# A change to a kernel

A Trainium2 kernel in Tile. Each change is traced through the code before it is run; then its result is given, and at the end why.

## The inputs

From the reference program:

~~~python
D_MODEL = 1024
BATCH = 1
SEQ = 1024
DEPTH = 1
ROPE_THETA = 10000.0
RMS_EPS = 1e-6
NEG_INF = -1e30
MLA_HEADS = 8
MLA_Q_RANK = 256
MLA_KV_RANK = 128
MLA_NOPE_DIM = 64
MLA_ROPE_DIM = 32
MLA_V_DIM = 64
MLA_QK_DIM = MLA_NOPE_DIM + MLA_ROPE_DIM
MLA_WIDTH = MLA_HEADS * MLA_V_DIM
Q_BLOCK = 128
DIL_CONFIGS = ((128, 1), (512, 4), (2048, 16))
DIL_GROUPS = len(DIL_CONFIGS)
DIL_HEADS_PER_GROUP = 8
DIL_HEAD_DIM = 64
DIL_HEADS = DIL_GROUPS * DIL_HEADS_PER_GROUP
DIL_QKV_WIDTH = DIL_HEADS * DIL_HEAD_DIM
DIL_WIDTH = DIL_HEADS_PER_GROUP * DIL_HEAD_DIM
IN_SPLITS = (MLA_Q_RANK, MLA_KV_RANK, MLA_ROPE_DIM, MLA_WIDTH,
             DIL_QKV_WIDTH, DIL_QKV_WIDTH, DIL_QKV_WIDTH, DIL_WIDTH,
             D_MODEL, D_MODEL)
IN_WIDTH = sum(IN_SPLITS)
kernel_name = "hybrid_mla_dilated_gated_encoder"
_drawn_inputs = setup_inputs
def setup_inputs(seed: int = 0) -> dict:
    key = jax.random.key(seed)
    ks = jax.random.split(key, 14)
    f32 = jnp.float32
    def normal(k, shape, fan_in):
        return jax.random.normal(k, shape, f32) * fan_in ** -0.5
    def gain(k, shape):
        return 1.0 + 0.02 * jax.random.normal(k, shape, f32)
    x = jax.random.normal(ks[0], (BATCH, SEQ, D_MODEL), f32)
    positions = jnp.broadcast_to(jnp.arange(SEQ, dtype=jnp.int32)[None, :], (BATCH, SEQ))
    return {
        "x": x,
        "positions": positions,
        "attn_norm_g": gain(ks[1], (DEPTH, D_MODEL)),
        "w_in": normal(ks[2], (DEPTH, D_MODEL, IN_WIDTH), D_MODEL),
        "b_gate": 0.02 * jax.random.normal(ks[3], (DEPTH, 2 * D_MODEL), f32),
        "mla_q_norm_g": gain(ks[4], (DEPTH, MLA_Q_RANK)),
        "mla_kv_norm_g": gain(ks[5], (DEPTH, MLA_KV_RANK)),
        "w_uq": normal(ks[6], (DEPTH, MLA_Q_RANK, MLA_HEADS * MLA_QK_DIM), MLA_Q_RANK),
        "w_ukv": normal(ks[7], (DEPTH, MLA_KV_RANK, MLA_HEADS * (MLA_NOPE_DIM + MLA_V_DIM)), MLA_KV_RANK),
        "w_o_mla": normal(ks[8], (DEPTH, MLA_WIDTH, D_MODEL), MLA_WIDTH),
        "w_o_dil": normal(ks[9], (DEPTH, DIL_WIDTH, D_MODEL), DIL_WIDTH),
        "w_out": normal(ks[10], (DEPTH, D_MODEL, D_MODEL), D_MODEL),
        "final_norm_g": gain(ks[11], (D_MODEL,)),
    }
def setup_inputs(seed=0):
    import zlib
    import numpy as np
    out = dict(_drawn_inputs(seed))
    spreads = {}
    factors = {'attn_norm_g': 8.0,
     'b_gate': 21.74,
     'mla_q_norm_g': 8.0,
     'mla_kv_norm_g': 8.0,
     'final_norm_g': 8.012}
    for name, (base, spread) in spreads.items():
        noise = np.random.default_rng([zlib.crc32(name.encode()), seed]).standard_normal(out[name].shape)
        drawn = base * np.exp(spread * noise) if base else spread * noise
        out[name] = __import__('jax').numpy.asarray(drawn.astype(out[name].dtype))
    for name, factor in factors.items():
        out[name] = (out[name] * factor).astype(out[name].dtype)
    return out
~~~

## The kernel

This version passes the check below. Parts that the changes do not touch are left out, as marked.

~~~python
from contextlib import ExitStack
import numpy as np
import concourse.bacc as bacc
import concourse.bass as bass
import concourse.tile as tile
from concourse import mybir
from concourse.bass_utils import run_bass_kernel_spmd
F32 = mybir.dt.float32
F32R = mybir.dt.float32r
I32 = mybir.dt.int32
AF = mybir.ActivationFunctionType
ALU = mybir.AluOpType
AX = mybir.AxisListType
PSUM = bass.MemoryType.PSUM
DRAM = bass.MemoryType.DRAM
S = 1024
D = 1024
EPS = 1e-6
NEG = -8e30
MAGIC = 12582912.0
INV_2PI = 0.15915493667125702
C_2PI = (6.28125, 0.0019350051879882812, 3.019915981956753e-07, 2.5579538487363607e-12)
# ... lines 23 to 33 stand in the diff
ZG = (4, 5, 6, 7, 0, 1, 2, 3, *range(16, 24), *range(8, 16))
def run_all(gen):
    while True:
        try:
            next(gen)
        except StopIteration as e:
            return e.value
class Net:
# ... lines 42 to 44 left out
    def feed(self, n):
        self.owed += n
        while self.owed >= 1:
            self.owed -= 1
            if self.manual:
                next(self.fill, None)
                continue
            with self.tc.issue_after(self.anchor.ins):
                next(self.fill, None)
    def dma(self, out, in_):
        out, in_ = (x.bitcast(F32) if x.dtype == F32R else x for x in (out, in_))
        self.nc.sync.dma_start(out=out, in_=in_)
# ... lines 57 to 61 left out
    def split(self, raw, h, l, sub):
        self.nc.scalar.copy(out=h, in_=raw)
        sub.tensor_tensor(out=l, in0=raw, in1=h.bitcast(F32), op=ALU.subtract)
# ... lines 65 to 68 left out
    def wtile(self, src, wp=None, n=8, bufs=4, raw=None):
# ... lines 70 to 74 left out
        for k in range(0, n, 4):
# ... lines 76 to 78 left out
            self.split(raw[:, k:k + m], h[:, :m], l[:, :m], self.nc.gpsimd)
            w.append((h, l))
        return w
    def at(self, w, i):
        return tuple(x[:, i % 4] for x in w[i // 4])
    def proj_steps(self, w, half, pool):
        ps = pool.tile([128, 512], F32, name="pj")
        t = slice(half * 512, half * 512 + 512)
        for kc in range(8):
            self.mm3(ps, *self.at(w, kc), self.hTh[:, kc, t], self.hTl[:, kc, t], kc == 0, kc == 7)
            if kc < 7:
                yield
# ... lines 91 to 98 left out
        self.ident, self.ga, self.gq, self.hb, self.iv = c[:, 0:128], c[:, 128:136], c[:, 136:139], c[:, 139:155], c[:64, 155:156]
# ... lines 100 to 106 left out
        for _ in range(3):
# ... lines 108 to 127 left out
    def latent_proj(self, lp, wl, xp, pj):
# ... lines 129 to 135 left out
        for half in range(2):
            ps = [pj.tile([128, 512], F32, name="pj") for _ in range(4)]
# ... lines 138 to 148 left out
            for kc, t in todo:
                ts = slice(512 * half + 128 * t, 512 * half + 128 * t + 128)
# ... lines 151 to 160 left out
    def token_factors(self, xp, pp):
# ... lines 162 to 169 left out
        pt = pp.tile([128, 512], F32, name="pj")
# ... lines 171 to 222 left out
    def latents(self, up, lp, tp, pj):
# ... lines 224 to 226 left out
        for half in range(2):
# ... lines 228 to 242 left out
            for i in range(4):
                w = 128 if i < 3 else 64
                pt = pj.tile([128, 512], F32, name="pj")
# ... lines 246 to 265 left out
                ps = pj.tile([128, 512], F32, name="pj")
# ... lines 267 to 281 left out
                ps = pj.tile([128, 512], F32, name="pj")
# ... lines 283 to 288 left out
                ps = pj.tile([128, 512], F32, name="pj")
# ... lines 290 to 309 left out
            ps = pj.tile([128, 512], F32, name="pj")[:, :256]
# ... lines 311 to 335 left out
        for kc in range(4):
# ... lines 337 to 374 left out
        for kc in range(4):
            self.mm3(out, w[0][:, kc], w[1][:, kc], act[0][:, kc], act[1][:, kc], k < 4 and kc == 0, k in (1, 4, 5, 6) and kc == 3, skip=True)
    def block_steps(self, n, item, ps, tp):
# ... lines 378 to 381 left out
        def copied(i, x):
            tmp[i] = tp.tile([128, 512], F32, name="st_c", bufs=2)
            act.copy(out=tmp[i], in_=x)
# ... lines 385 to 387 left out
        add = lambda x, i: v.tensor_tensor(out=x, in0=x, in1=tmp[i], op=ALU.add)
# ... lines 389 to 397 left out
        _, g, quad, which = item
# ... lines 399 to 401 left out
        st = {}
# ... lines 403 to 408 left out
        def rope(half, pa, pb):
# ... lines 410 to 412 left out
            def sines():
                for i, x in enumerate((pb, pa)):
                    m.append(tp.tile([128, 512], F32, name=f"rope_m{i}"))
# ... lines 416 to 436 left out
        def low(half, o):
            if g < 2:
                for i in range(2):
                    x, y = views(half, i, o[i])
                    v.tensor_tensor(out=y[1], in0=x, in1=y[0].bitcast(F32), op=ALU.subtract)
# ... lines 442 to 458 left out
        put(11, lambda: low(0, (b, c)))
        put(12, lambda: high(1, (d, a)))
        put(12, lambda: store(0))
        put(12, lambda: low(1, (d, a)))
        put(13, lambda: store(1))
        return steps
    def blocks(self, items, tp, pp):
# ... lines 466 to 469 left out
        steps, ps = {}, {}
# ... lines 471 to 476 left out
        with self.tc.manual_schedule():
            for x in range(1, places + 14):
                n, k = divmod(x - 1, 7)
                j = x - 1
                if j < places:
                    if k == 0:
                        ps[n] = {c: pp.tile([128, 512], F32, name=f"st_{c}{n % 2}") for c in "abcd"}
# ... lines 484 to 499 left out
    def piece(self, src, j, half, zj, br, x, z):
# ... lines 501 to 504 left out
        self.split(x, br[0][:, j, c], br[1][:, j, c], self.nc.gpsimd)
    def fillers(self):
        nc, tc, a = self.nc, self.tc, self.a
        todo = [(j, half) for j in range(4) for half in range(2)]
        with tc.tile_pool(name="zt", reuse_waits="tile", bufs=2, side="right") as tp:
            z_tile = lambda: tp.tile([128, 512], F32, name="zg_z")
            t_tile = lambda: tp.tile([128, 512], F32, name="zg_t")
            tiles = ZG
            src = lambda n: a["wt"][T_ZM + tiles[n]]
            raw, ahead = self.raw, self.ahead
# ... lines 515 to 529 stand in the diff
                for half in range(2):
                    ps = self.pj.tile([128, 512], F32, name="pj")
                    t = slice(half * 512, half * 512 + 512)
                    for kc in range(8):
                        self.mm3(ps, *self.at(w, kc), self.hTh[:, kc, t], self.hTl[:, kc, t], kc == 0, kc == 7)
                        if half == 0 and kc == 0 and n + 2 < len(tiles):
# ... lines 536 to 551 stand in the diff
                    yield
            while todo:
                while not self.dil_done:
                    yield
# ... lines 556 to 558 left out
        right = lambda name, stack, bufs=1: stack.enter_context(tc.tile_pool(name=name, reuse_waits="tile", bufs=bufs, side="right"))
# ... lines 560 to 567 left out
        for dt in range(8):
            if dt % 2 == 0:
                w = self.wtile(a["wod"][dt // 2])
            for half in range(2):
                c = slice(512 * half, 512 * half + 512)
                t, ps = yield from self.o_proj(1, dt, half, w, dt % 2 * 4, range(4), self.brd, t_tile(), self.pj)
                m1[dt, half] = self.m1_pool.tile([128, 512], F32, name=f"m1_{dt}{half}")
                nc.vector.scalar_tensor_tensor(out=m1[dt, half], in0=t, scalar=1.0, in1=ps, op0=ALU.add, op1=ALU.mult)
# ... lines 576 to 578 left out
                yield
        while todo:
            while todo[0][0] >= self.mla_done:
                yield
            j, h2 = todo.pop(0)
            self.piece(self.ma, j, h2, j, self.brm, x_tile(), t_tile())
        for dt in range(8):
            if dt % 2 == 0:
                w = self.wtile(a["wom"][dt // 2], n=6)
            for half in range(2):
                c = slice(512 * half, 512 * half + 512)
                t, ps = yield from self.o_proj(0, dt, half, w, dt % 2 * 3, range(3), self.brm, t_tile(), self.pj)
                nc.vector.scalar_tensor_tensor(out=t, in0=t, scalar=1.0, in1=ps, op0=ALU.add, op1=ALU.mult)
                nc.gpsimd.tensor_tensor(out=m1[dt, half], in0=t, in1=m1[dt, half], op=ALU.add)
                self.early.append((half, dt))
                yield
                if self.stop:
                    return
    def o_proj(self, i, dt, half, w, w0, js, br, t, pp, w3=None):
        c = slice(512 * half, 512 * half + 512)
        ps = pp.tile([128, 512], F32, name="pj")
        self.dma(t, self.gt[8 * i + dt][:, c])
        for j in js:
            wh, wl = self.at(w3, dt) if j == 3 and w3 else self.at(w, w0 + j)
            self.mm3(ps, wh, wl, br[0][:, j, c], br[1][:, j, c], j == js[0], j == js[-1])
            if j < js[-1]:
                yield
        return t, ps
    def mla_attention(self, ap, pp):
        nc = self.nc
        v = nc.vector
        for pair in range(4):
            num = [self.bp.tile([128, 512], F32, name=f"num{i}") for i in range(2)]
            nm = ap.tile([128, 2, 8], F32, name="m_nm", bufs=2)
            den = ap.tile([128, 2, 8], F32, name="m_den", bufs=2)
            for hh in range(2):
                h = pair * 2 + hh
# ... lines 616 to 620 left out
                    self.dma(q[64 + 16 * c:80 + 16 * c], self.qr[c][16 * h:16 * h + 16])
                self.dma(k[0:64], self.kn[64 * h:64 * h + 64])
                self.dma(k[64:96], self.kp)
# ... lines 624 to 630 stand in the diff
                        qs = slice(128 * qb, 128 * qb + 128)
                        s = self.sp2.tile([128, S], F32, name="s_mla")
                        for kb in range(2):
                            ks = slice(512 * kb, 512 * kb + 512)
                            self.anchor = self.mm3(s[:, ks], q[:, 0, qs], q[:, 1, qs], k[:, 0, ks], k[:, 1, ks], True, True)
                        v.tensor_reduce(out=nm[:, hh, qb:qb + 1], in_=s, axis=AX.X, op=ALU.max, negate=True)
                        self.feed(FEED[0])
                        p = self.p_first.pop() if self.p_first else self.bp.tile([128, S], F32, name="p", bufs=3)
                        nc.scalar.activation(out=p, in_=s, func=AF.Exp, bias=nm[:, hh, qb:qb + 1], accum_out=den[:, hh, qb:qb + 1])
                        P.append(p)
                    if hh and u % 2:
                        r = self.mla_factors(pair, u // 2, den, ap, pp)
                    a_out = av[:, 256 * (u % 2):256 * (u % 2) + 256]
                    for cp in range(4):
                        pt = pp.tile([128, 512], F32, name="pt", bufs=NB_PT)
                        for c2 in range(2):
                            for b2 in range(2):
                                kc = cp * 2 + c2
                                o = c2 * 256 + b2 * 128
                                self.anchor = nc.tensor.transpose(pt[:, o:o + 128], P[b2][:, 128 * kc:128 * kc + 128], self.ident)
                        self.feed(FEED[1])
                        ph = ap.tile([128, 512], F32R, name="pt_h", bufs=2)
                        pl = ap.tile([128, 512], F32R, name="pt_l", bufs=2)
                        self.split(pt, ph, pl, v)
# ... lines 655 to 659 left out
                    if u % 2 == 1:
                        self.av_sum(av, num[u // 2][64 * hh:64 * hh + 64], ap)
                        if hh:
                            if pair == 3:
                                while self.brm is None:
                                    next(self.fill)
                            self.mla_finish(pair, u // 2, num, r, ap)
            self.mla_done = pair + 1
    def mla_factors(self, pair, half, den, ap, pp):
        nc = self.nc
        v = nc.vector
        d = ap.tile([128, 2, 4], F32, name="m_d", bufs=2)
        v.tensor_scalar(out=d, in0=den[:, :, 4 * half:4 * half + 4], scalar1=2.0, scalar2=None, op0=ALU.mult)
# ... lines 673 to 679 stand in the diff
        for hh in range(2):
            self.dma(r[64 * hh:64 * hh + 64], self.mr[pair, half, hh].partition_broadcast(64))
        return r
    def mla_finish(self, pair, half, num, r, ap):
# ... lines 684 to 690 left out
        z = ap.tile([128, 512], F32, name="bc", bufs=NB_BC)
        self.dma(z, self.zs[3][:, c])
        nc.gpsimd.tensor_tensor(out=z, in0=z, in1=r, op=ALU.mult)
        nc.vector.tensor_tensor(out=x, in0=x, in1=z, op=ALU.mult)
# ... lines 695 to 701 stand in the diff
            i0, i1 = view(i0), view(i1)
        nc.vector.tensor_tensor(out=out, in0=i0, in1=i1, op=ALU.add)
    def soft_block(self, s, mask, p, st, g, hh, b):
        nc = self.nc
        nm, den = st[:, g, 0, hh, b:b + 1], st[:, g, 1, hh, b:b + 1]
        nc.vector.tensor_tensor_reduce(out=p, in0=s, in1=mask, op0=ALU.add, op1=ALU.min, scale=-0.125, scalar=3e38, accum_out=nm)
        nc.scalar.activation(out=p, in_=p, func=AF.Exp, scale=-1.0, bias=nm, accum_out=den)
    def dil_head(self, pair, g, hh, st, nums, ap, dx, pp):
        nc = self.nc
        mm = nc.tensor.matmul
        h = 2 * pair + hh
        out = slice(64 * hh, 64 * hh + 64)
# ... lines 714 to 726 left out
        def unit(u):
            x = {}
            def scores():
# ... lines 730 to 737 stand in the diff
                    if g == 0:
                        qs, kb = slice(128 * b, 128 * b + 128), k[:, 128 * b:128 * b + 256]
                    else:
# ... lines 741 to 751 stand in the diff
                for n, (c, i) in enumerate(order):
                    nc.tensor.transpose(pt[:, 128 * n:128 * n + 128], x["p"][:, 256 * i + 128 * c:256 * i + 128 * c + 128], self.ident)
                if g == 0:
                    t0 = 128 * (u // 2 * 9 + 1 + 4 * (u % 2))
# ... lines 756 to 768 stand in the diff
                            r = y.rearrange("p (s q) -> p s q", q=128)[:, s0]
# ... lines 770 to 790 stand in the diff
        v = nc.vector
        mm = nc.tensor.matmul
        o = {}
        def load_qk():
            q = o["q"] = self.op.tile([128, 2, 8, 2, 64], F32, name="op_b", bufs=2)
            k = o["k"] = self.op.tile([128, 2, 8, 64], F32, name="op_a", bufs=2)
            for hh in range(2):
                h = 2 * pair + hh
                for e in range(2):
                    r, c = slice(64 * e, 64 * e + 64), slice(512 * e, 512 * e + 512)
                    nc.gpsimd.memset(q[r, hh, :, 1 - e], 0.0)
                    self.dma(q[r, hh, :, e], self.dq[2][h].rearrange("c r p t -> (c r) (p t)")[:, c].rearrange("r (b m) -> r b m", b=8))
                    self.dma(k[r, hh], self.dk[2][h].rearrange("c r p t -> (c r) (p t)")[:, c].rearrange("r (b m) -> r b m", b=8))
        def load_v():
            vz = o["v"] = self.op.tile([128, 16, 2, 64], F32, name="op_c", bufs=2)
            for hh in range(2):
                r, c = slice(64 * hh, 64 * hh + 64), slice(128 * pair + 64 * hh, 128 * pair + 64 * hh + 64)
                nc.gpsimd.memset(vz[r, :, 1 - hh], 0.0)
                self.dma(vz[r, :, hh], self.dv[2].rearrange("(j u) x -> j u x", u=16)[:, :, c])
        def unit(u):
# ... lines 811 to 827 stand in the diff
                    c = slice(128 * i, 128 * i + 128)
# ... lines 829 to 848 stand in the diff
        for pair in range(4):
            st, nums = {}, {}
            for g in range(2):
                for hh in range(2):
                    items.append(self.dil_head(pair, g, hh, st, nums, ap, dx, pp))
            items.append(self.dil_classes(pair, st, nums, ap, dx, pp))
            ends[len(items) - 1] = self.combine(pair, st, nums, ap, dx, pp)
        for n, it in enumerate(items):
            for k, x in enumerate(it[2]):
                units.append((*x, n if k == len(it[2]) - 1 else None))
        for it in items[:2]:
            it[0]()
# ... lines 861 to 888 stand in the diff
        nc = self.nc
        v = nc.vector
        o = {}
# ... lines 892 to 898 left out
            if g == 0:
                return w
            return w.rearrange("p h (m c) -> p h m c", c=DIL[g])
# ... lines 902 to 908 stand in the diff
            sn = o["sn"] = dx.tile([16, 3, 4, 64], F32, name="c_sn", bufs=1)
            for g in range(3):
                n = DIL[g]
                src = self.sd[pair, g].rearrange("a h t -> (a h t)")
                self.dma(sn[:, g].rearrange("p q (c m) -> p (q c) m", c=n), src.rearrange("(y x m) -> x y m", y=4 * n, x=16))
        def differences():
            w = o["w"] = dx.tile([16, 4, 2, 64], F32, name="c_w", bufs=1)
# ... lines 916 to 918 left out
            for g in range(3):
                v.tensor_tensor(out=wv(g, g), in0=wv(3, g), in1=nat(0, g), op=ALU.subtract)
        def exponents():
            nc.scalar.activation(out=o["w"][:, 0:3], in_=o["w"][:, 0:3], func=AF.Exp)
        def factors():
            w = o["w"]
            dd = o["d"] = dx.tile([16, 3, 2, 64], F32, name="c_d", bufs=1)
            for g in range(3):
                x = dd[:, g] if g == 0 else dd[:, g].rearrange("p h (m c) -> p h m c", c=DIL[g])
                v.tensor_tensor(out=x, in0=wv(g, g), in1=nat(1, g), op=ALU.mult)
            v.tensor_tensor(out=dd[:, 0], in0=dd[:, 0], in1=dd[:, 1], op=ALU.add)
            v.tensor_tensor(out=dd[:, 0], in0=dd[:, 0], in1=dd[:, 2], op=ALU.add)
        def quotients():
# ... lines 932 to 937 left out
        def spread(half, gs):
            c = slice(512 * half, 512 * half + 512)
            for g in gs:
                r = o[g, half] = ap.tile([128, 512], F32, name="bc", bufs=NB_BC)
                for h in range(2):
                    self.dma(r[64 * h:64 * h + 64], self.rr[pair, 2 * g + h, c].partition_broadcast(64))
        def weighted(half, gs):
            c = slice(512 * half, 512 * half + 512)
            for g in gs:
                v.tensor_tensor(out=nums[g][:, c], in0=nums[g][:, c], in1=o[g, half], op=ALU.mult)
                if g:
# ... lines 949 to 957 stand in the diff
        with tc.tile_pool(name="w3", reuse_waits="tile", bufs=1) as w3p, tc.tile_pool(name="wo", reuse_waits="tile", bufs=1) as wp, tc.tile_pool(name="mg", reuse_waits="tile", bufs=1) as mp:
            w3 = self.wtile(a["wom3"], wp=w3p, bufs=2)
            oh = wp.tile([128, 8, D], F32R, name="wout_h")
# ... lines 961 to 966 left out
            for half in range(2):
                left = [dt for dt in range(8) if (half, dt) not in order]
                a1, a2 = ([dt for dt in left if early(half, dt) == e] for e in (False, True))
                order += [(half, x) for _, x in sorted([((i + .5) / len(y), x) for y in (a1, a2) for i, x in enumerate(y)])]
# ... lines 971 to 973 left out
            for half, dt in order:
                c = slice(512 * half, 512 * half + 512)
                t = mp.tile([128, 512], F32, name="gate", bufs=5)
                if not early(half, dt):
                    if dt // 2 not in w:
                        w[dt // 2] = self.wtile(a["wom"][dt // 2], n=6)
                    t, ps = run_all(self.o_proj(0, dt, half, w[dt // 2], dt % 2 * 3, range(4), self.brm, t, pp, w3))
                else:
                    t, ps = run_all(self.o_proj(0, dt, half, None, 0, [3], self.brm, t, pp, w3))
                v.scalar_tensor_tensor(out=t, in0=t, scalar=1.0, in1=ps, op0=ALU.add, op1=ALU.mult)
                nc.gpsimd.tensor_tensor(out=t, in0=t, in1=self.m1[dt, half], op=ALU.add)
                mh[dt, half] = self.m1_pool.tile([128, 512], F32R, name=f"m1_{dt}{half}")
                self.split(t, mh[dt, half], ml[:, dt, c], v)
# ... lines 987 to 989 left out
                self.split(raw, oh[:, kc, cs], ol[:, kc, cs], v)
            self.brm_pool.close()
            with tc.tile_pool(name="fin", reuse_waits="tile", bufs=2) as tp:
# ... lines 993 to 995 left out
                for t in range(8):
                    ts = slice(128 * t, 128 * t + 128)
                    x = tp.tile([128, D], F32, name="x_res")
                    self.dma(x, a["x"][ts, :])
# ... lines 1000 to 1002 left out
                    for i, (lo, hi) in enumerate(zip(cuts, cuts[1:])):
                        cs = slice(lo, hi)
                        ps = pp.tile([128, 512], F32, name="pj")[:, :hi - lo]
                        for n, kc in enumerate(done[t // 4]):
                            self.mm3(ps, mh[kc, t // 4][:, 128 * (t % 4):128 * (t % 4) + 128], ml[:, kc, ts], oh[:, kc, cs], ol[:, kc, cs], n == 0, n == 7)
                        v.scalar_tensor_tensor(out=x[:, cs], in0=ps, scalar=0.5, in1=x[:, cs], op0=ALU.mult, op1=ALU.add)
                        nc.scalar.activation(out=y[:, cs], in_=x[:, cs], func=AF.Square, accum_out=ss[:, i:i + 1])
                        nc.gpsimd.tensor_tensor(out=x[:, cs], in0=x[:, cs], in1=gf[:, cs], op=ALU.mult)
                        if i == 0:
                            v.tensor_scalar(out=ss[:, 0:1], in0=ss[:, 0:1], scalar1=0.5 / D, scalar2=0.5 * EPS, op0=ALU.mult, op1=ALU.add)
                        else:
                            v.scalar_tensor_tensor(out=ss[:, i:i + 1], in0=ss[:, i:i + 1], scalar=0.5 / D, in1=ss[:, i - 1:i], op0=ALU.mult, op1=ALU.add)
# ... lines 1015 to 1017 left out
                    self.dma(a["out"][ts, 512:D], y[:, 512:D])
                    self.dma(a["out"][ts, 0:512], y[:, 0:512])
    def run(self):
        tc, nc = self.tc, self.nc
        with ExitStack() as ctx:
# ... lines 1023 to 1030 left out
            self.zs, self.gt = dt("s_zs", (8, 128, S)), dt("s_gt", (16, 128, S))
            self.ma, self.da = dt("s_ma", (4, 128, S)), dt("s_da", (4, 128, S))
            self.mr, self.sd, self.rr = dt("s_mr", (4, 2, 2, 512)), dt("s_sd", (4, 3, 2, 2, S)), dt("s_rr", (4, 6, S))
            cp = ctx.enter_context(tc.tile_pool(name="const", reuse_waits="tile", bufs=1))
# ... lines 1035 to 1040 left out
            self.wp = ctx.enter_context(tc.tile_pool(name="wp", reuse_waits="tile", bufs=2, side="right"))
            hp = self.ht_pool.enter_context(tc.tile_pool(name="ht", reuse_waits="tile", bufs=1, side="right"))
            self.R = hp.tile([128, S], F32, name="R")
            self.hTh = hp.tile([128, 8, S], F32R, name="hT_h")
            self.hTl = hp.tile([128, 8, S], F32R, name="hT_l")
            with tc.tile_pool(name="wpx", reuse_waits="tile", bufs=2, side="right") as self.wpx, tc.tile_pool(name="cosd", reuse_waits="tile", bufs=1, side="right") as dpool, ExitStack() as sums:
                with tc.tile_pool(name="pj_a", reuse_waits="tile", bufs=NB_A, space=PSUM) as pj, tc.tile_pool(name="dvp", reuse_waits="tile", bufs=3, side="right") as vp:
                    with tc.tile_pool(name="lp", reuse_waits="tile", bufs=1) as lp, tc.tile_pool(name="pj_l", reuse_waits="tile", bufs=8 - NB_A, space=PSUM) as pl:
                        with tc.tile_pool(name="wl", reuse_waits="tile", bufs=1) as wl, tc.tile_pool(name="xp", reuse_waits="tile", bufs=3) as xp:
                            self.latent_proj(lp, wl, xp, pj)
# ... lines 1051 to 1057 left out
                        with tc.tile_pool(name="cosm", reuse_waits="tile", bufs=1) as mpool, tc.tile_pool(name="up", reuse_waits="tile", bufs=1) as lp:
# ... lines 1059 to 1061 left out
                            with tc.tile_pool(name="lt", reuse_waits="tile", bufs=2) as tp:
                                self.latents(up, lp, tp, pl)
                            self.dil_v(0, 0, vp, pj)
                            self.dil_v(0, 1, vp, pj)
                    sp = sums.enter_context(tc.tile_pool(name="sums", reuse_waits="tile", bufs=1))
                    with tc.tile_pool(name="bs", reuse_waits="tile", bufs=1) as tp:
                        self.block_sums(sp, tp)
                        self.dil_v(1, 0, vp, pj)
                    for g, quad in ((1, 1), (2, 0), (2, 1)):
                        self.dil_v(g, quad, vp, pj)
                    for x in (self.cos_d, self.sin_d):
                        for half in range(2):
                            c = slice(512 * half, 512 * half + 512)
                            nc.gpsimd.tensor_tensor(out=x[:, c], in0=x[:, c], in1=self.R[:, c], op=ALU.mult)
# ... lines 1076 to 1081 left out
                with tc.tile_pool(name="dt", reuse_waits="tile", bufs=1, side="right") as tp, tc.tile_pool(name="st", reuse_waits="tile", bufs=1, space=PSUM) as pp:
                    self.blocks([(T_QK + (g * 2 + quad) * 4 + which * 2, g, quad, which) for quad in range(2) for g in range(3) for which in range(2)], tp, pp)
            at = ExitStack()
            pp = ctx.enter_context(tc.tile_pool(name="at", reuse_waits="tile", bufs=1, space=PSUM))
            self.dil_done, self.mla_done, self.brm, self.early, self.stop = False, 0, None, [], False
            self.manual, self.whole = True, False
# ... lines 1088 to 1094 stand in the diff
                    with tc.manual_schedule():
# ... lines 1096 to 1106 stand in the diff
                    self.dil_done = True
                    self.mla_attention(ap, pp)
                    self.stop = True
                    for _ in self.fill:
                        pass
            at.close()
            with tc.tile_pool(name="yo", reuse_waits="tile", bufs=5, space=PSUM) as py:
                self.output(py)
            self.end_pools.close()
def _layout(inputs):
# ... lines 1117 to 1121 left out
    tiles = [416 + 128 * i + ar(128) for i in range(4)]
    tiles += [5536 + 128 * i + ar(128) for i in range(4)]
    tiles += [6048 + 128 * i + ar(128) for i in range(16)]
    for g in range(3):
        for quad in range(2):
            for base in (928, 2464):
                for c in range(2):
                    tiles.append(np.concatenate([base + (g * 8 + quad * 4 + j) * 64 + c * 32 + ar(32) for j in range(4)]))
# ... lines 1130 to 1140 left out
    mask = lambda m: f(np.where(m, np.float32(0), np.float32(NEG)).astype(np.float32))
# ... lines 1142 to 1148 left out
    return {
# ... lines 1150 to 1163 left out
        "masks": f(np.concatenate([mask(m).reshape(128, -1) for m in (m0, m1)], 1)),
# ... lines 1165 to 1176 left out
~~~

## The check

Each version is built for the chip and then run in the instruction-level simulator with its race detector on. The run must end, and the outputs must be finite and agree with the reference within bounds. A version can fail by a data race, a semaphore race, a deadlock, NaN or inf, wrong values, a read of memory that it has not written, or a refusal by the build. The simulator fills memory that was never written with NaN and refuses most reads of bytes that still belong to an earlier tile. Tile gives a tile its slot at its first write; tiles of one tag take their slots in the order in which the code first writes them, while other ready work may be reordered; a deadlock over slots is found when the kernel is built.

## Change 1, to the kernel above

~~~diff
--- before.py
+++ after.py
@@ -23,11 +23,11 @@
 PI_LO = 3.1415925
 QK_SCALE = float(np.float32(96.0 ** -0.5))
 FIRST_FEED = 19
-DIL_FEED = ((1.65, 1.6), (1.25, 1.2), (2.5, 2.5), (1.5, 1.5))
-FEED = (1.0, 1.0)
-NB_BC = 6
+DIL_FEED = (1.43, 1.43, 2.5, 2)
+FEED = (0.95, 0.95)
+NB_BC = 5
 NB_A = 6
-NB_S, NB_PT, NB_AV = 3, 2, 1
+NB_S, NB_PT, NB_AV = 2, 2, 1
 DIL = (1, 4, 16)
 T_ZM, T_QK = 0, 24
 LEAD = 5
@@ -515,15 +515,15 @@
             def after(i, half, ps):
                 z, t = z_tile(), t_tile()
                 c = slice(half * 512, half * 512 + 512)
-                nc.vector.tensor_tensor(out=z, in0=ps, in1=self.R[:, c], op=ALU.mult)
+                yield nc.vector.tensor_tensor(out=z, in0=ps, in1=self.R[:, c], op=ALU.mult)
                 if i < 8:
-                    nc.scalar.activation(out=t, in_=z, func=AF.Tanh, scale=0.5)
+                    yield nc.scalar.activation(out=t, in_=z, func=AF.Tanh, scale=0.5)
                     nc.gpsimd.tensor_tensor(out=t, in0=t, in1=z, op=ALU.mult)
-                    nc.gpsimd.tensor_tensor(out=t, in0=t, in1=z, op=ALU.add)
+                    yield nc.gpsimd.tensor_tensor(out=t, in0=t, in1=z, op=ALU.add)
                     self.dma(self.zs[i][:, c], t)
                 else:
-                    nc.scalar.activation(out=t, in_=z, func=AF.Tanh, scale=0.5, bias=self.hb[:, i - 8:i - 7])
-                    self.dma(self.gt[i - 8][:, c], t)
+                    yield nc.scalar.activation(out=t, in_=z, func=AF.Tanh, scale=0.5, bias=self.hb[:, i - 8:i - 7])
+                    yield self.dma(self.gt[i - 8][:, c], t)
             self.tail = None
             for n, i in enumerate(tiles):
                 w = ahead
@@ -536,16 +536,15 @@
                             raw.append(self.wload(src(n + 2)))
                         if half == 0 and kc == 4 and n + 1 < len(tiles):
                             ahead = self.wtile(None, raw=raw.pop(0))
-                        if kc == 0 and self.tail:
-                            self.tail()
-                            self.tail = None
+                        if kc % 2 == 0 and self.tail:
+                            next(self.tail, None)
                         self.whole = kc == 7
                         if kc < 7:
                             yield
                     if self.manual:
-                        self.tail = lambda i=i, half=half, ps=ps: after(i, half, ps)
+                        self.tail = after(i, half, ps)
                     else:
-                        after(i, half, ps)
+                        self.tail = run_all(after(i, half, ps))
                     if self.dil_done and todo:
                         j, h2 = todo.pop(0)
                         self.piece(self.da, j, h2, 4 + j, self.brd, z_tile(), t_tile())
@@ -624,7 +623,7 @@
                 self.dma(vv, self.mv.rearrange("(c p) x -> p c x", p=128)[:, :, 128 * h:128 * h + 128])
                 for u in range(4):
                     if u % 2 == 0:
-                        av = pp.tile([128, 512], F32, name="av", bufs=NB_AV)
+                        av = self.avp.tile([128, 512], F32, name="av2")
                     P = []
                     for b2 in range(2):
                         qb = u * 2 + b2
@@ -673,7 +672,7 @@
         v.reciprocal(out=d, in_=d)
         tp = pp.tile([128, 512], F32, name="pt", bufs=NB_PT)
         nc.tensor.transpose(tp[:8, :128], d.rearrange("p h b -> p (h b)"), self.ident)
-        ds = ap.tile([128, 512], F32, name="av_t", bufs=1)[:8, :128]
+        ds = ap.tile([128, 512], F32, name="av_t", bufs=2)[:8, :128]
         nc.scalar.copy(out=ds, in_=tp[:8, :128])
         self.dma(self.mr[pair, half].rearrange("h (b t) -> (h b) t", t=128), ds)
         r = ap.tile([128, 512], F32, name="bc", bufs=NB_BC)
@@ -695,7 +694,7 @@
         self.split(x, self.brm[0][:, 3, c], self.brm[1][:, 3, c], nc.vector)
     def av_sum(self, av, out, ap, view=None):
         nc = self.nc
-        t = ap.tile([128, 512], F32, name="av_t", bufs=1)[:64]
+        t = ap.tile([128, 512], F32, name="av_t", bufs=2)[:64]
         nc.scalar.copy(out=t, in_=av[64:128])
         i0, i1 = av[0:64], t
         if view is not None:
@@ -730,8 +729,7 @@
                 q, k = o["q"], o["k"]
                 if "st" not in st:
                     st["st"] = dx.tile([128, 3, 2, 2, 8], F32, name="d_st", bufs=2)
-                s = self.sp.tile([128, 512], F32, name="s_ps", bufs=NB_S)
-                p = x["p"] = dx.tile([128, 512], F32, name="p", bufs=3)
+                s = x["s"] = self.sp.tile([128, 512], F32, name="s_ps", bufs=NB_S)
                 for i in range(2):
                     b = u * 2 + i
                     c = slice(256 * i, 256 * i + 256)
@@ -741,11 +739,19 @@
                         qs, kb = slice(512 * i + 128 * u, 512 * i + 128 * u + 128), k[:, :S].rearrange("p (x r m) -> p r x m", x=2, r=4)[:, u]
                     mm(s[:, c], q[:, 0, qs], kb, start=True, stop=False)
                     mm(s[:, c], q[:, 1, qs], kb, start=False, stop=True)
+            def maxima():
+                p = x["p"] = dx.tile([128, 512], F32, name="p", bufs=3)
                 for i in range(2):
                     b = u * 2 + i
                     c = slice(256 * i, 256 * i + 256)
                     mask = self.mask0[1 if b == 0 else 2 if b == 7 else 0] if g == 0 else self.mask1[i]
-                    self.soft_block(s[:, c], mask, p[:, c], st["st"], g, hh, b)
+                    nc.vector.tensor_tensor_reduce(out=p[:, c], in0=x["s"][:, c], in1=mask, op0=ALU.add, op1=ALU.min, scale=-0.125, scalar=3e38, accum_out=st["st"][:, g, 0, hh, b:b + 1])
+            def exponentials():
+                for i in range(2):
+                    b = u * 2 + i
+                    p = x["p"][:, 256 * i:256 * i + 256]
+                    nm, den = (st["st"][:, g, y, hh, b:b + 1] for y in range(2))
+                    nc.scalar.activation(out=p, in_=p, func=AF.Exp, scale=-1.0, bias=nm, accum_out=den)
             def transposes():
                 pt = pp.tile([128, 512], F32, name="pt", bufs=NB_PT)
                 order = ((0, 0), (1, 0), (0, 1), (1, 1)) if g == 0 else ((0, 0), (0, 1), (1, 0), (1, 1))
@@ -756,13 +762,17 @@
                     x["t"] = [y[:, t0:t0 + 512] for y in self.pt0]
                 else:
                     x["t"] = [ap.tile([128, 512], F32R, name=f"pt_{c}", bufs=2) for c in "hl"]
-                self.split(pt, *x["t"], nc.vector)
+                x["pt"] = pt
+                nc.scalar.copy(out=x["t"][0], in_=pt)
+            def low():
+                h, l = x["t"]
+                nc.vector.tensor_tensor(out=l, in0=x["pt"], in1=h.bitcast(F32), op=ALU.subtract)
             def values():
                 vv = o["v"]
                 if g == 0:
                     if u % 2 == 0:
                         return
-                    av = pp.tile([128, 512], F32, name="av", bufs=NB_AV)
+                    av = o["av"] = self.avp.tile([128, 512], F32, name="av2", bufs=2)
                     z = u // 2 * 9
                     for c, (w, s0) in enumerate(((0, slice(z + 1, z + 10, 8)), (0, slice(z + 2, z + 4)), (1, slice(z + 4, z + 6)), (2, slice(z + 6, z + 8)), (2, slice(z, z + 9, 8)))):
                         for n, y in enumerate(self.pt0):
@@ -770,21 +780,28 @@
                             mm(av[:, 128 * w:128 * w + 256], vv[:, 2 * u - 2 + c], r, start=c == 0 and n == 0, stop=c == 4 and n == 1, skip_group_check=True)
                 else:
                     if u % 2 == 0:
-                        o["av"] = pp.tile([128, 512], F32, name="av", bufs=NB_AV)
+                        o["av"] = self.avp.tile([128, 512], F32, name="av2", bufs=2)
                     av = o["av"]
                     for c in range(2):
                         for n, y in enumerate(x["t"]):
                             mm(av[:, 256 * (u % 2):256 * (u % 2) + 256], vv[:, 2 * u + c], y[:, 256 * c:256 * c + 256], start=c == 0 and n == 0, stop=c == 1 and n == 1)
+            def copied():
+                if u % 2:
+                    t = x["av"] = o["av"], ap.tile([128, 512], F32, name="av_t", bufs=2)[:64]
+                    nc.scalar.copy(out=t[1], in_=t[0][64:128])
+            def result():
                 if u % 2 == 0:
                     return
                 if g not in nums:
                     nums[g] = dx.tile([128, S], F32, name="num", bufs=4)
+                y = x["av"][0][0:64], x["av"][1]
                 if g == 0:
-                    self.av_sum(av, nums[g][out, 512 * (u // 2):512 * (u // 2) + 512], ap)
+                    n = nums[g][out, 512 * (u // 2):512 * (u // 2) + 512]
                 else:
-                    nv = nums[g][out].rearrange("p (m r) -> p r m", r=4)
-                    self.av_sum(av, nv[:, u - 1:u + 1], ap, lambda y: y.rearrange("p (r m) -> p r m", r=2))
-            return scores, transposes, values
+                    n = nums[g][out].rearrange("p (m r) -> p r m", r=4)[:, u - 1:u + 1]
+                    y = [z.rearrange("p (r m) -> p r m", r=2) for z in y]
+                nc.vector.tensor_tensor(out=n, in0=y[0], in1=y[1], op=ALU.add)
+            return scores, maxima, exponentials, transposes, low, values, copied, result
         return load_qk, load_v, [(g, *unit(u)) for u in range(4)]
     def dil_classes(self, pair, st, nums, ap, dx, pp):
         nc = self.nc
@@ -811,17 +828,20 @@
             x = {}
             b4 = slice(4 * u, 4 * u + 4)
             def scores():
-                nm, den = (st["st"][:, 2, i].rearrange("p h b -> p b h") for i in range(2))
                 s = self.sp.tile([128, 512], F32, name="s_ps", bufs=NB_S)
-                s4 = s.rearrange("p (b h m) -> p b h m", b=4, h=2)
+                s4 = x["s"] = s.rearrange("p (b h m) -> p b h m", b=4, h=2)
                 for i in range(4):
                     for hh in range(2):
                         mm(s4[:, i, hh], o["q"][:, hh, 4 * u + i].rearrange("p e m -> p (e m)"), o["k"][:, hh, 4 * u + i], start=True, stop=True)
+            def maxima():
+                s4 = x["s"]
+                nm = st["st"][:, 2, 0].rearrange("p h b -> p b h")
                 v.tensor_reduce(out=nm[:, b4], in_=s4, axis=AX.X, op=ALU.max, negate=True)
                 p = x["p"] = dx.tile([128, 512], F32, name="p", bufs=3)
                 p4 = x["p4"] = p.rearrange("p (b h m) -> p b h m", b=4, h=2)
                 v.tensor_tensor(out=p4, in0=s4, in1=nm[:, b4].unsqueeze(3).to_broadcast([128, 4, 2, 64]), op=ALU.add)
-                nc.scalar.activation(out=p, in_=p, func=AF.Exp, scale=0.125)
+            def exponentials():
+                nc.scalar.activation(out=x["p"], in_=x["p"], func=AF.Exp, scale=0.125)
             def transposes():
                 pt = pp.tile([128, 512], F32, name="pt", bufs=NB_PT)
                 for i in range(4):
@@ -829,20 +849,22 @@
                     nc.tensor.transpose(pt[:, c], x["p"][:, c], self.ident)
                 ph = x["t"] = ap.tile([128, 512], F32, name="pt_h", bufs=2)
                 nc.scalar.copy(out=ph, in_=pt)
-                nm, den = (st["st"][:, 2, i].rearrange("p h b -> p b h") for i in range(2))
+            def low():
+                den = st["st"][:, 2, 1].rearrange("p h b -> p b h")
                 v.tensor_reduce(out=den[:, b4], in_=x["p4"], axis=AX.X, op=ALU.add)
                 if u:
                     v.tensor_scalar(out=st["st"][:, 2, 0], in0=st["st"][:, 2, 0], scalar1=0.125, scalar2=None, op0=ALU.mult)
             def values():
-                av = pp.tile([128, 512], F32, name="av", bufs=NB_AV)
+                av = x["av"] = self.avp.tile([128, 512], F32, name="av2", bufs=2)
                 for i in range(8):
                     c = slice(64 * i, 64 * i + 64)
                     mm(av[:, c], o["v"][:, 8 * u + i].rearrange("p h d -> p (h d)"), x["t"][:, c], start=True, stop=True)
+            def result():
                 if 2 not in nums:
                     nums[2] = dx.tile([128, S], F32, name="num", bufs=4)
                 nv = nums[2].rearrange("p (j c) -> p c j", c=16)
-                v.tensor_copy(nv[:, 8 * u:8 * u + 8], av.rearrange("p (c j) -> p c j", c=8))
-            return scores, transposes, values
+                v.tensor_copy(nv[:, 8 * u:8 * u + 8], x["av"].rearrange("p (c j) -> p c j", c=8))
+            return scores, maxima, exponentials, transposes, low, values, lambda: None, result
         return load_qk, load_v, [(2, *unit(u)) for u in range(2)]
     def dil_attention(self, ap, dx, pp):
         items, units, ends = [], [], {}
@@ -861,28 +883,34 @@
             it[1]()
         later = {}
         N = len(units)
-        for t in range(-2, N + 10):
-            if t == -2:
-                for _ in range(FIRST_FEED):
-                    next(self.fill)
-            if 0 <= t < N:
-                units[t][2]()
+        def do(k, what):
+            if 0 <= k < N:
+                units[k][1 + what]()
+        for _ in range(FIRST_FEED):
+            next(self.fill)
+        for t in range(-2, N + 11):
             g = units[min(max(t, 0), N - 1)][0] if t <= N else 3
-            self.feed(DIL_FEED[g][0])
+            do(t, 3)
+            do(t + 2, 0)
+            do(t + 2, 1)
+            do(t, 4)
             if t + 2 < N:
-                _, scores, _, _, last = units[t + 2]
-                scores()
+                last = units[t + 2][-1]
                 if last is not None and last + 2 < len(items):
                     items[last + 2][0]()
-            self.feed(DIL_FEED[g][1])
+            self.feed(DIL_FEED[g])
+            do(t - 2, 6)
+            do(t + 2, 2)
+            do(t - 2, 7)
+            self.feed(DIL_FEED[g])
+            do(t - 1, 5)
             if 1 <= t <= N:
-                last = units[t - 1][4]
-                units[t - 1][3]()
+                last = units[t - 1][-1]
                 if last is not None:
                     if last + 2 < len(items):
                         items[last + 2][1]()
                     for k, f in ends.get(last, {}).items():
-                        later.setdefault(t + k, []).append(f)
+                        later.setdefault(t + 1 + k, []).append(f)
             for f in later.pop(t, []):
                 f()
     def combine(self, pair, st, nums, ap, dx, pp):
@@ -902,7 +930,7 @@
         def statistics():
             tp = pp.tile([128, 512], F32, name="pt", bufs=NB_PT)
             nc.tensor.transpose(tp[:96, :128], st["st"].rearrange("p g a h b -> p (g a h b)"), self.ident)
-            ts = ap.tile([128, 512], F32, name="av_t", bufs=1)[:96, :128]
+            ts = ap.tile([128, 512], F32, name="av_t", bufs=2)[:96, :128]
             nc.scalar.copy(out=ts, in_=tp[:96, :128])
             self.dma(self.sd[pair].rearrange("g a h (b t) -> (g a h b) t", t=128), ts)
         def by_token():
@@ -949,9 +977,9 @@
                     nc.gpsimd.tensor_tensor(out=nums[0][:, c], in0=nums[0][:, c], in1=nums[g][:, c], op=ALU.add)
             if half and 2 in gs:
                 self.dma(self.da[pair], nums[0])
-        return {0: statistics, 1: by_token, 3: differences, 4: lambda: (exponents(), factors()), 5: quotients,
-                6: lambda: (spread(0, range(3)), spread(1, range(3))),
-                8: lambda: weighted(0, range(3)), 9: lambda: weighted(1, range(3))}
+        return {-1: statistics, 0: by_token, 3: differences, 4: lambda: (exponents(), factors()), 5: quotients,
+                6: lambda: (spread(0, range(3)), spread(1, (0, 1))),
+                8: lambda: (weighted(0, (0, 1)), spread(1, (2,))), 9: lambda: (weighted(0, (2,)), weighted(1, (0,))), 10: lambda: weighted(1, (1, 2))}
     def output(self, pp):
         nc, a, tc = self.nc, self.a, self.tc
         v = nc.vector
@@ -1088,7 +1116,7 @@
             self.fill = self.fillers()
             with tc.tile_pool(name="op", reuse_waits="tile", bufs=1) as self.op, tc.tile_pool(name="ap", reuse_waits="tile", bufs=1) as ap:
                 with tc.tile_pool(name="dx", reuse_waits="tile", bufs=1) as dx, tc.tile_pool(name="at_s", reuse_waits="tile", bufs=1, space=PSUM) as self.sp, \
-                        tc.tile_pool(name="pj_b", reuse_waits="tile", bufs=2, space=PSUM) as self.pj:
+                        tc.tile_pool(name="pj_b", reuse_waits="tile", bufs=2, space=PSUM) as self.pj, tc.tile_pool(name="av_b", reuse_waits="tile", bufs=2, space=PSUM) as self.avp:
                     self.pt0 = [dx.tile([128, 19 * 128], F32R, name=f"pt0_{c}") for c in "hl"]
                     for x in self.pt0:
                         nc.gpsimd.memset(x.bitcast(F32).rearrange("p (s q) -> p s q", q=128)[:, 0:19:9], 0.0)
@@ -1096,11 +1124,10 @@
                         self.dil_attention(ap, dx, pp)
                         while not self.whole:
                             next(self.fill)
-                        if self.tail:
-                            self.tail()
-                            self.tail = None
-                        self.manual = False
+                        run_all(self.tail)
+                        self.manual, self.tail = False, None
                 self.pj = at.enter_context(tc.tile_pool(name="pj_c", reuse_waits="tile", bufs=1, space=PSUM))
+                self.avp = at.enter_context(tc.tile_pool(name="av_c", reuse_waits="tile", bufs=NB_AV, space=PSUM))
                 with tc.tile_pool(name="brd", reuse_waits="tile", bufs=1) as self.bp, tc.tile_pool(name="at_s2", reuse_waits="tile", bufs=2, space=PSUM) as self.sp2:
                     self.p_first = [self.bp.tile([128, S], F32, name="p", bufs=3)]
                     self.brd = [self.bp.tile([128, 4, S], F32R, name=f"brd_{c}") for c in "hl"]
~~~

### Trace

**Step 1. The hunks in order.**
- Constants: `DIL_FEED` becomes four scalars, `FEED` 0.95, `NB_BC` 6 to 5, `NB_S` 3 to 2.
- `after` becomes a generator, advanced by `next(self.tail, None)` at even `kc`. It touches tags `zg_z` and `zg_t`.
- MLA `av` moves to pool `self.avp`, tag `av2`.
- `av_t` goes from 1 to 2 bufs in `mla_factors`, `av_sum` and `statistics`.
- `dil_head` and `dil_classes` units are cut into eight phases. The tags are `d_st`, `s_ps`, `p`, `pt`, `pt_h`/`pt_l`, `av2`, `av_t` and `num`.
- The `dil_attention` loop is re-staged, and `later` keys become `t + 1 + k`.
- `combine` gets new keys -1 to 10 and a split `spread`/`weighted`.
- `run` adds pools `av_b` and `av_c` and drains the tail with `run_all(self.tail)`.

**Step 2. PSUM banks.** In the dilated phase `s_ps` takes 2, `pj_b` 2, `pt` 2 and `av2` 2, for a sum of 8. In the MLA phase `pt` takes 2, `pj_c` 1, `av_c` 1 and `at_s2` 2 tiles of 4 KiB (4 banks), for a sum of 8. The Trainium skill's PSUM page gives 8 banks per partition, so both phases fit. In SBUF, `av_t` adds 2 KiB and `bc` drops 2 KiB.

**Step 3. The tail generator.** For `i < 8` the yields follow the multiply, the Tanh and the second gpsimd op, and the DMA comes after the last yield. Calls at kc 0, 2, 4 and 6 give multiply, Tanh, gpsimd pair, DMA. For `i >= 8`, kc 0, 2 and 4 do all the work and kc 6 ends it. Every tail is therefore finished before the half that replaces it ends. Can `run_all(self.tail)` meet None? The loop before it stops only when `self.whole` is true. That flag is set at kc 7, and `self.tail = after(i, half, ps)` follows before the next yield, so a generator is there. In non-manual mode `run_all(after(...))` returns None, which the `and self.tail` test accepts.

Feed total: 19 first, then g0/g1 over 66 trips at 2.86 is about 189, g2 over 9 trips at 5 is 45, and g3 over 10 trips at 4 is 40. That makes about 293, below the 24·2·8 = 384 steps in `ZG`.

**Step 4. Phase indices.** The unit tuple is (g, scores, maxima, exponentials, transposes, low, values, copied, result, last). `units[k][1 + what]` maps 0 to 7 onto the eight phases and `[-1]` is `last`. `dil_classes` supplies `lambda: None` for copied, so its length matches.

**Step 5. Short-lived tags.** In trip t the order is transposes(t), scores(t+2), maxima(t+2), low(t), feed, copied(t-2), exponentials(t+2), result(t-2), feed, values(t-1), then `later`.
- `s_ps`: written and read in the same trip, so 2 slots suffice.
- `p`: p(t+2) is first written while at most p(t) and p(t+1) are live. p(t-1) had its last read in the trip before, in transposes(t-1) or, for g = 2, low(t-1), so 3 slots suffice.
- `pt_h`: tiles t-1 and t are live until values(t-1), so 2 slots suffice.
- `av2`: values(k) runs in trip k+1 and copied/result(k) in trip k+2, ahead of values(k+1). For g = 1, `o["av"]` is captured by copied(u+1) before values(u+2) replaces it.
- `pt0`: transposes of the next head's u = 0 write segments 1 to 4 while values(3) reads 9 to 18. These are disjoint.

**Step 6. Operands of the new result.** `in0` is PSUM partitions 0 to 63 and `in1` is an SBUF `av_t` tile on the same partitions. That is one PSUM input on VectorE, which the skill's PSUM page allows. The views match those of `av_sum`.

**Step 7. Statistics at key -1.** With T the first unit of a pair, its last unit is T+17, seen at trip T+18. Key -1 gives `later[T+18]`, popped at the end of that same trip. low(T+17), which writes the g = 2 `den` and scales `nm`, ran in trip T+17. All 96 statistics columns are written, and `by_token` follows in T+19. The early key is sound.

**Step 8. Tag `bc`.** `spread(0, range(3))` and `spread(1, (0, 1))` take 5 tiles against `NB_BC` = 5. `weighted(0, (0, 1))` then reads two of them before `spread(1, (2,))` takes the sixth, so this order fits.

**Step 9. Tag `num`, `bufs=4`.** Both sides of its lifetime moved, so the first two pairs are run by hand. In a pair, units T..T+7 are g = 0, T+8..T+15 are g = 1, and T+16 and T+17 are g = 2. A `num` tile is first written in result(k), in trip k+2. For g < 2 the first such unit is u = 1, because even u returns early.

Pair 0 (T = 0):
- nums[0]: result(1), trip 3.
- nums[1]: result(9), trip 11.
- nums[2]: result(16), trip 18.

Pair 1 (T = 18):
- nums'[0]: result(19), trip 21. All four slots are now taken.
- nums'[1]: result(27), trip 29. Unit 27 is 18 + 9, which is g = 1, hh = 0, u = 1. This is the fifth tile.

When does pair 0 give up a slot? `last` for unit 17 is met at t = 18, and `later.setdefault(t + 1 + k, [])` with k = 10 gives trip 29. That entry is `10: lambda: weighted(1, (1, 2))`. It multiplies half 1 of nums[1] and nums[2] on VectorE, adds both into nums[0] on GpSimd, and stores nums[0] through `self.dma(self.da[pair], nums[0])`. All three pair 0 tiles are thus live until the end of trip 29.

**Step 10. Order within trip 29.** `do(t - 2, 7)` runs result(27), whose `nc.vector.tensor_tensor(out=n, ...)` is the first write of nums'[1]. The `for f in later.pop(t, [])` loop comes last in the trip. Could another slot be free? nums'[0] holds the fourth and is read by pair 1's own combine much later. Could the scheduler move `weighted` ahead? `dil_attention` is called under `tc.manual_schedule()`, so the VectorE stream keeps written order, and the skill describes that queue as strict FIFO. The add in result(27) waits for a slot. Each of the three older tiles is released only after VectorE multiplies queued behind that add; nums[0]'s adds and store depend on those multiplies too. The cycle closes.

**Step 11. Check against the version before.** There, nums'[1] was first written in values(27) at trip 28, and the last `weighted` was key 9 at `t + k` = 27. The release came one trip ahead. The change delays the write by one trip and the release by two, and the margin is gone. Nothing in the shown lines raises `bufs=4`.

**Step 12. Remaining places.** `d_st` has 2 bufs: pair 2's tile is first written in trip 34, and pair 0's is last read at 18. `c_sn`, `c_w` and `c_d` are used within key 0 to about key 5, with pairs 18 trips apart. `brd`/`at_s2` and MLA's `av2` with one buffer keep their earlier counts. No further fault appears.

**Step 13. Weighing.** The only fault found is the slot cycle on `num` at trip 29. It is fixed by the written order, so it holds on every run, and it should be found when the kernel is built, before any value is computed. The forecast is a deadlock over slots: result(27) on VectorE waits for pair 0's `weighted(1, (1, 2))` queued behind it.

Verdict before the run: it deadlocks (chance of passing: 4 in 100).

### Result

The version deadlocked.

~~~text
DeadlockException: Deadlock detected!
Tile num_6231 (needed by I-6232, InstTensorTensor from kernel.py::803) is waiting for a slot of tag 'num' (without tag= or offset=, a tile's tag is its name) of pool 'dx' (bufs=4); all of that tag's slots are held by num_5078, num_5412, num_5723, num_5859.
Tile av2_6332 (needed by I-6333, InstMatmult from kernel.py::787) is waiting for a slot of tag 'av2' (without tag= or offset=, a tile's tag is its name) of pool 'av_b' (bufs=2); all of that tag's slots are held by av2_6154, av2_6236.
If the tiles on a line above must be live at the same time, raise bufs= for their tag or give some of them another tag.
  line 1202, in kernel: r = run_bass_kernel_spmd(program(arrays), [arrays], core_ids=[0])
  line 1197, in program: with tile.TileContext(nc, schedule_with_timeline_sim=True) as tc:
~~~

## Trying a fix

Steps 9 and 10 found it: num_6231 is the fifth `num`, held off by num_5078, num_5412, num_5723, num_5859 (bufs=4). Weighting nums[1] at key 9 frees one slot earlier. Same staging slip: pair 3's key 10 falls at trip 83, but `range(-2, N + 11)` ends at 82.

~~~diff
--- before.py
+++ after.py
@@ -889,5 +889,5 @@
         for _ in range(FIRST_FEED):
             next(self.fill)
-        for t in range(-2, N + 11):
+        for t in range(-2, N + 12):
             g = units[min(max(t, 0), N - 1)][0] if t <= N else 3
             do(t, 3)
@@ -980,5 +980,5 @@
         return {-1: statistics, 0: by_token, 3: differences, 4: lambda: (exponents(), factors()), 5: quotients,
                 6: lambda: (spread(0, range(3)), spread(1, (0, 1))),
-                8: lambda: (weighted(0, (0, 1)), spread(1, (2,))), 9: lambda: (weighted(0, (2,)), weighted(1, (0,))), 10: lambda: weighted(1, (1, 2))}
+                8: lambda: (weighted(0, (0, 1)), spread(1, (2,))), 9: lambda: (weighted(0, (2,)), weighted(1, (0, 1))), 10: lambda: weighted(1, (2,))}
     def output(self, pp):
         nc, a, tc = self.nc, self.a, self.tc
~~~

Both halves of nums[1] are now consumed by trip 28, so result(27) gets its slot in trip 29; the third `num` of pair 1 comes in trip 36, after the other two are free. With N = 72, trip 83 now runs and stores da[3]. The extra trip feeds four more steps, still below 384. No buffer grows. What remains is a fault in left-out lines or in tag `bc`. Chance of passing: 87 in 100.

The patched version passed the check.

The run confirms that the slot cycle on `num` is gone and shows no other fault; the patched version was not run on a chip. The patch cures both faults for the check, though no run tested the `N + 12` hunk alone. It gives up one trip of delay for one multiply and add, and adds a trip to the loop. `bufs=5` for `num` was another place, if SBUF has room, but would still need the longer range.

## Why change 1 failed

A tile takes its slot at its first write, as the check states; that it holds it until its last use is inferred, and the four holders in the message agree. Before the change the release came one trip ahead of the write that needed it.

The second fault has its own rule: an entry of `later` runs only if its trip lies inside the loop. Before the change the largest entry, at 72 + 9 = 81, was met by `range(-2, N + 10)`.

On a chip. The build stops while the instructions are being ordered, so no program exists and nothing reaches a chip.

The trace in hindsight. Steps 9 and 10 decided it, and step 11's counts also hold.

Step 12 is false where it says "No further fault appears", and step 13 repeats it by weighing one fault alone. Pair 3's last `weighted` is filed one trip past the end of the loop, so it never runs and the store to `self.da[3]` is never issued. The deadlock came first and hid this. In the patched version `range(-2, N + 12)` reaches that trip.

Step 10 assumed that `tc.manual_schedule()` keeps the written order on VectorE, which the printed code does not define. The message agrees with it. The message's `av2` line is a consequence of the `num` wait: result(27) cannot read its tile, the tile of values(28) is held behind it, and values(30) finds both slots taken. The pass of the patched version bears out, for the check, what steps 5, 7 and 8 conclude on `s_ps`, `p`, `bc` and the early `statistics` key.

To carry over. When a change re-stages a software pipeline in written order, recompute for each shared tag the trip of the first write that needs a reused slot and the trip of the last use that frees it. If both fall in one trip, read which of them stands first. In either case the freeing use must not depend on work queued behind that write. Check also that the largest delayed key of the last item still falls inside the loop's range.
